# A change to a kernel

A Trainium2 kernel in Tile. Each change is traced through the code before it is run; then its result is given, and at the end why.

## The inputs

From the reference program:

~~~python
D_MODEL = 1024
BATCH = 1
SEQ = 256
DEPTH = 2
GRID_W = 64
CTX_LEN = 256
N_MIXERS = 2
HEAD_DIM = 64
DA_HEADS = D_MODEL // (2 * HEAD_DIM)
NA_HEADS = D_MODEL // HEAD_DIM
NA_WIN_ROWS = 8
NA_WIN_COLS = 16
D_FF = ((8 * D_MODEL + 3 * 256 - 1) // (3 * 256)) * 256
ROPE_THETA = 10000.0
Q_BLOCK = 128
EPS = 1e-6
DEPTH_2 = 1
D_CONV = D_MODEL
CONV_WIDTH = 3
MLA_HEADS = 8
QK_NOPE = 128
QK_ROPE = 64
V_HEAD = 128
Q_LORA = 256
KV_LORA = 128
MEM_LEN = 256
MEM_HEADS = 4
MEM_HEAD_DIM = D_MODEL // MEM_HEADS
N_EXPERTS = 16
EXPERT_FF = 1024
CAPACITY_FACTOR = 2
IN_COLS = 3 * D_CONV + Q_LORA + KV_LORA + QK_ROPE + 2 * D_MODEL
_drawn_inputs = setup_inputs
def setup_inputs(seed=0):
    out = dict(first_inputs(seed))
    for name, value in second_inputs(seed + 1).items():
        if name != "x":
            out[name + "_2"] = value
    return out
def setup_inputs(seed=0):
    import zlib
    import numpy as np
    out = dict(_drawn_inputs(seed))
    spreads = {}
    factors = {'norm_mix': 2.88,
     'da_lambda_q1': 4.303,
     'da_lambda_k1': 8.0,
     'da_subln': 3.575,
     'na_rpb': 8.0,
     'norm_mix_g_2': 2.962,
     'conv_b_2': 5.307,
     'q_norm_g_2': 8.0,
     'kv_norm_g_2': 8.0,
     'b_gate_2': 5.979,
     'norm_mem_g_2': 8.0,
     'norm_memkv_g_2': 8.0,
     'norm_moe_g_2': 3.894,
     'norm_final_g_2': 2.828}
    for name, (base, spread) in spreads.items():
        noise = np.random.default_rng([zlib.crc32(name.encode()), seed]).standard_normal(out[name].shape)
        drawn = base * np.exp(spread * noise) if base else spread * noise
        out[name] = __import__('jax').numpy.asarray(drawn.astype(out[name].dtype))
    for name, factor in factors.items():
        out[name] = (out[name] * factor).astype(out[name].dtype)
    return out
~~~

## The kernel

This version passes the check below. Parts that the changes do not touch are left out, as marked.

~~~python
from contextlib import ExitStack
import numpy as np
import concourse.bass as bass
import concourse.tile as tile
from concourse import mybir
F32 = mybir.dt.float32
BF16 = mybir.dt.bfloat16
F32R = mybir.dt.float32r
AF = mybir.ActivationFunctionType
ALU = mybir.AluOpType
AX = mybir.AxisListType
PSUM = bass.MemoryType.PSUM
DRAM = bass.MemoryType.DRAM
P = 128
D = 1024
KD = 8
FF = 2816
NB = FF // P
EPS = 1e-6
LAM_INIT = 0.8 - 0.6 * float(np.exp(-0.3 * 0))
# ... lines 21 to 27 stand in the diff
         ("da_subln", 1), ("norm_final_g_2", 8)]
_VOFF = {}
_n = 0
for _name, _r in _VECS:
    _VOFF[_name] = _n
    _n += _r
NVEC = _n
def _consts():
    f = np.float32
    ident = np.eye(P, dtype=f)
# ... lines 38 to 53 left out
    ones = np.ones((P, P), f)
# ... lines 55 to 59 left out
    slots = np.tile(np.arange(1, CAP + 1, dtype=f)[None, :], (P, 1))
    parts = [("ident", ident), ("ones", ones), ("tri", tri), ("slots", slots),
# ... lines 62 to 66 left out
    return np.ascontiguousarray(np.concatenate([a for _, a in parts], axis=1)), off
_CONST, _COFF = _consts()
_CCUT = (0, _COFF["cos"][0], _COFF["c2"][0], _CONST.shape[1])
def _bcast_rows(ap, n):
    return bass.AP(tensor=ap.tensor, offset=ap.offset, ap=[[0, P], [1, n]])
# ... lines 72 to 80 stand in the diff
        self.src, self.r0, self.nk, self.c0, self.ncol, self.uses, self.late = src, r0, nk, c0, ncol, uses, late
        self.view, self.item, self.ready = None, 0, 0.0
class _Item:
    def __init__(self, fn, raw=None, views=()):
        self.fn, self.raw, self.views, self.got, self.low, self.done = fn, raw, list(views), [], [], False
class _H:
    pass
def _body(tc, I, out, dbg=None):
    nc = tc.nc
    ctx = ExitStack()
    cnt = [0]
    def T(pool, shape, dt=F32, tag=None, bufs=None):
        cnt[0] += 1
        kw = {} if bufs is None else {"bufs": bufs}
        SZ[(pool.name, tag)] = (max(SZ.get((pool.name, tag), (0, 0))[0], int(np.prod(shape[1:])) * 4), bufs or pool.bufs)
        return pool.tile(shape, dt, tag=tag, name=f"{tag}_{cnt[0]}", **kw)
    def pool(stack, name, bufs=1, **kw):
        return stack.enter_context(tc.tile_pool(name=name, bufs=bufs, reuse_waits="tile", **kw))
    with ctx:
        ctx.enter_context(tc.manual_schedule())
        dram = ctx.enter_context(tc.tile_pool(name="dram", bufs=1, space=DRAM))
        cp = pool(ctx, "cp")
        small = pool(ctx, "small", 8)
        pss = ExitStack()
        ps_s = pool(pss, "ps_s", 2, space=PSUM)
        ps_po = pool(pss, "ps_po", 1, space=PSUM)
        PS = {"mm": pool(pss, "ps_mm", 3, space=PSUM), "t": pool(pss, "ps_t", 2, space=PSUM)}
# ... lines 108 to 113 left out
        h_l = T(cp, [P, KD, 256], tag="h_l")
        nc.gpsimd.memset(negh, -0.5)
        def C(name):
            a, b = _COFF[name]
            g = sum(a >= c for c in _CCUT[1:])
            return cst[g][:, a - _CCUT[g]:b - _CCUT[g]]
# ... lines 120 to 123 left out
        def copy_alt(dst, src):
            alt[0] += 1
            if alt[0] % 2:
                nc.scalar.activation(dst, src, AF.Copy)
            else:
                nc.vector.tensor_copy(dst, src)
        def tp_tile():
            return T(PS["t"], [P, 512], tag="tp")
        def mm_tile():
            return T(PS["mm"], [P, 512], tag="mm")
        def s_tile():
            return T(ps_s, [P, 512], tag="s")
# ... lines 136 to 140 left out
        W = {}
        clock = [0.0]
        later = []
        side = {"queue": [], "active": [], "done": 0, "since": 0, "acc": 0.0, "quantum": 1.0, "stagger": 3}
        def defer(us, fn):
            later.append((clock[0] + us, fn))
        def run_later(force=False):
            while True:
                due = [x for x in later if force or x[0] <= clock[0]]
# ... lines 150 to 199 left out
        state = {"load": 0, "live": 0, "busy": 0, "item": 0, "dma": 0.0, "late": 0, "hold": False, "strict": True, "used": 0}
        raws, lates = [], []
        extra_loads, spare = [], []
        drip = [0, 0]
        def add(fn, raw=None, views=()):
            it = _Item(fn, raw, views)
            if raw is not None:
                lst = lates if raw.late else raws
                if not lst or lst[-1] is not raw:
                    raw.item = len(items)
                    lst.append(raw)
            items.append(it)
            if drip[0] and raw is not None and not raw.late:
                drip[1] += 1
                if drip[1] % drip[0] == 0:
                    pour(1)
# ... lines 216 to 250 left out
        def split_next(it):
            rv = it.views[len(it.got)](it.raw.view)
# ... lines 253 to 259 left out
            def low():
                if low in it.low:
                    it.low.remove(low)
                    nc.vector.tensor_sub(lv, rv, hv.bitcast(F32))
                    it.raw.uses -= 1
                    if it.raw.uses == 0:
                        state["live"] -= 1
# ... lines 267 to 293 left out
        def mm3(ps, lhs, rhs, first, last):
            lh, ll = lhs
            rh, rl = rhs
            nc.tensor.matmul(ps, lh, rh, start=first, stop=False)
            nc.tensor.matmul(ps, lh, rl, start=False, stop=False)
            nc.tensor.matmul(ps, ll, rh, start=False, stop=last)
            spend(0.65 if ps.shape[1] > 256 else 0.33)
        class Op:
# ... lines 302 to 305 left out
            def pop(self):
                key, fn = self.steps.pop(0)
                self.todo.remove(key)
                fn()
            def need(self, k=None, s=None):
                while (self.nk if k is None else k + 1) > len(self.hi) and not self.todo:
                    clock[0] += 0.2
                    run_later()
                for i in sorted(self.owed):
                    if k is None or i <= k:
                        self.owed[i]()
                while self.todo if k is None else (s, k) in self.todo:
                    if self.steps:
                        self.pop()
# ... lines 320 to 322 left out
            def pace(self, us, step):
                def one():
                    if self.steps:
                        self.pop()
                        if self.steps:
                            defer(step, one)
                defer(us, one)
            def at(self, k, t0, n):
                return self.hi[k][:, t0:t0 + n], self.lo[k][:, t0:t0 + n]
        def add_B(src, r0, nk, c0, ncols, X, t0, nt, sink, first=False):
            def run(hls, m0, first=False):
                pss_ = [mm_tile() for _ in hls]
                segs = [(t, 256) for t in range(0, nt, 256)] if first else [(0, nt)]
                if not first:
                    X.need()
                for t, n in segs:
# ... lines 339 to 344 stand in the diff
                for j, ps in enumerate(pss_):
                    sink(m0 + j, ps[:, :nt])
            for cc in range(0, ncols, 256):
                raw = _Raw(src, r0, nk, c0 + cc, 256, 2)
                vs = [lambda v, j=j: v[:, :, j * P:(j + 1) * P] for j in range(2)]
                if first and cc == 0:
# ... lines 351 to 354 left out
        def add_A(src, r0, nk, c0, ncols, X, toks, sink):
            def run(hls, cc):
                X.need()
                for t in toks:
                    ps = mm_tile()
# ... lines 360 to 363 left out
            for cc in range(0, ncols, 256):
                vs = [lambda v, k0=k0: v[:, k0:min(k0 + 4, nk), :] for k0 in range(0, nk, 4)]
                add(lambda hls, cc=cc: run(hls, cc), _Raw(src, r0, nk, c0 + cc, 256, len(vs)), vs)
        def add_R(src, r0, nk, X, R, final, first=False):
            def run_first(hls, m0):
                n = 256 * len(R.streams)
                pss_ = [mm_tile() for _ in hls]
# ... lines 371 to 374 left out
                for j, ps in enumerate(pss_):
                    for s in range(len(R.streams)):
                        R.sink(m0 + j, s, ps[:, s * 256:s * 256 + 256], final)
            def run(hls, m0, segs, per, last):
                X.need()
                if last:
                    state["hold"] = True
                for gi, (t0, n) in enumerate(segs):
                    for j in range(len(hls) * per):
                        hv, lv = hls[j // per]
                        ps = tp_tile() if last and (j + gi) % 2 == 0 else mm_tile()
# ... lines 386 to 393 left out
            nt = 256 * len(R.streams)
# ... lines 395 to 407 left out
        def power(ms):
            r = T(small, list(ms.shape), tag=f"rstd{ms.shape[1]}", bufs=4)
            nc.gpsimd.tensor_tensor(r, ms, negh[:, :ms.shape[1]], ALU.pow)
            return r
        def mean_eps(ss, width, eps=EPS):
            ms = T(small, list(ss.shape), tag=f"ms{ss.shape[1]}", bufs=4)
            nc.vector.tensor_scalar(ms, ss, 1.0 / width, eps, ALU.mult, ALU.add)
            return ms
        def columns(pc, c, sqs, first=True, last=True):
            for i in range(2):
                for n, sq in enumerate(sqs):
                    nc.tensor.matmul(pc[:, c + i:c + i + 1], sq[:, i * P:(i + 1) * P], C("ones")[:, 0:1],
                                     start=(n == 0), stop=(n == len(sqs) - 1))
        def diagonals(r):
            dgs = []
            for i in range(2):
                dg = T(W["wk"], [P, P], tag="dg", bufs=2)
                nc.vector.tensor_scalar(dg, C("ident"), r[:, i:i + 1], None, ALU.mult)
# ... lines 426 to 429 left out
                nc.tensor.matmul(ps[:, i * P:(i + 1) * P], C("ones"), dg, start=True, stop=True)
# ... lines 431 to 456 left out
        def later_low(X, k, fn, us):
            def low():
                if X.owed.pop(k, None):
                    fn()
# ... lines 461 to 468 left out
        def direct(h, A, X, dst=None):
            def fn(k):
# ... lines 471 to 475 left out
                def low():
                    nc.vector.scalar_tensor_tensor(ol, h(k), A(k), oh.bitcast(F32), ALU.mult, ALU.subtract)
                    X.todo.remove((0, k))
# ... lines 479 to 490 left out
        class Residual:
# ... lines 492 to 514 left out
            def squares(self, m, s):
                hb = self.streams[s][:, m, :]
                for v in range(2 if self.scale2 else 1):
# ... lines 518 to 521 left out
                    else:
                        sq = T(W["wk"], [P, 256], tag="sq", bufs=4)
# ... lines 524 to 528 left out
            def finish(self, s):
# ... lines 530 to 559 left out
        MX = Op()
# ... lines 561 to 575 left out
                    nc.tensor.transpose(ps[:, t * P:(t + 1) * P], mem[:, t, k * P:(k + 1) * P], C("ident"))
# ... lines 577 to 596 left out
        def ada_steps(l, r):
            A = _H()
            def step(raw, k):
                if k == 0:
                    A.bt = T(wk, [P, 512], tag="adab")
                    nc.gpsimd.memset(A.bt, 0.0)
                    ab = I["ada_b"]
                    for j in range(4):
                        nc.gpsimd.dma_start(A.bt[32 * j:32 * j + 2, :], bass.AP(
                            tensor=ab.tensor, offset=ab.offset + l * 6144 + r * 2048 + j * 512,
                            ap=[[0, 2], [1, 512]]))
                    A.ps = mm_tile()
                for j in range(4):
                    nc.tensor.matmul(A.ps[32 * j:32 * j + 32, :], scT[:, k, :], raw[:, 0, j * 512:(j + 1) * 512],
                                     start=(k == 0), stop=(k == KD - 1))
                spend(0.9)
                if k == KD - 1:
                    A.row = A.bt
                    nc.vector.tensor_add(A.row, A.ps, A.bt)
                    defer(1.0, fin)
            def fin():
                pt = tp_tile()
                for s in range(4):
                    nc.tensor.transpose(pt[:, s * P:(s + 1) * P], A.row[:, s * P:(s + 1) * P], C("ident"))
                nc.vector.tensor_copy(
                    modT[:, l, r * 16:(r + 1) * 16, :].rearrange("p (j s) t -> p s j t", s=4),
                    pt.rearrange("p (s j t) -> p s j t", s=4, j=4)[:, :, :, 0:2])
            return [(lambda raw, k=k: step(raw, k), _Raw(I["ada_w"][l], k * P, 1, r * 2048, 2048, 1, True))
                    for k in range(KD)]
        bg = []
# ... lines 627 to 653 left out
        def start_x(s):
# ... lines 655 to 660 left out
            for i in range(2):
                dg = T(hidm, [P, P], tag="dg0", bufs=4)
                nc.vector.tensor_scalar(dg, C("ident"), r[:, i:i + 1], None, ALU.mult)
# ... lines 664 to 680 left out
        extra_loads.extend([lambda s=s: load_x(s) for s in (None, 0, 1)])
        add(start_mem)
        mk = [lambda c=c: add_B(wmkv, 0, KD, c, 256, MX, 0, 256, lambda m, ps: sink_mk(m + c // P, ps), first=True)
# ... lines 684 to 713 left out
        R = None
        for l in range(2):
# ... lines 716 to 754 left out
            def diff_unit(A, g, hh, qb):
                q_t, k_t, v_t = A.kv[g]
                at = A.at
                k0 = 0 if qb < 2 else 256
# ... lines 759 to 786 left out
                    nc.tensor.transpose(pt[:, kt * P:(kt + 1) * P], pp[:, kt * P:(kt + 1) * P], C("ident"))
# ... lines 788 to 791 left out
                po = T(ps_po, [P, 512], tag="po")
# ... lines 793 to 798 left out
                ss = T(small, [P, 1], tag="oss")
# ... lines 800 to 809 left out
                nc.tensor.transpose(pt2[:, :P], on, C("ident"))
                yield 1
                nc.scalar.activation(A.oT[:, 2 * g + hh, qb * P:(qb + 1) * P], pt2[:, :P], AF.Copy, scale=sub8)
            def neighbour_unit(A, g, pr, qb, share):
# ... lines 814 to 817 left out
                nm = T(small, [P, 2], tag="nm")
                sm = T(small, [P, 2], tag="sm")
                j0 = 2 - 2 * qb
                S = [s_tile() for _ in range(2)]
# ... lines 822 to 831 left out
                for a in range(2):
                    nc.scalar.activation(e[:, a, :], S[a], AF.Exp, bias=nm[:, a:a + 1], accum_out=sm[:, a:a + 1])
                yield 1
                r = T(small, [P, 2], tag="r")
                nc.vector.reciprocal(r, sm)
                for a in range(2):
                    nc.vector.tensor_scalar(e[:, a, :], e[:, a, :], r[:, a:a + 1], None, ALU.mult)
                yield 1
                for a in range(2):
                    pt = tp_tile()
                    for kt in range(4):
                        nc.tensor.transpose(pt[:, kt * P:(kt + 1) * P], e[:, a, kt * P:(kt + 1) * P], C("ident"))
                    yield 1
                    copy_alt(share.pT[:, a, :, qb * P:(qb + 1) * P], pt.rearrange("p (k q) -> p k q", k=4))
# ... lines 846 to 848 left out
                po = T(ps_po, [P, 512], tag="po")
                for kt in range(4):
                    for a in range(2):
                        c0 = (2 * pr + a) * 64
                        nc.tensor.matmul(po[64 * a:64 * a + 64, :256], v_t[:, kt, c0:c0 + 64],
                                         share.pT[:, a, kt, :], start=(kt == 0), stop=(kt == 3))
                yield 1
                copy_alt(A.oT[:, 2 * g + pr, :], po[:, :256])
            add(start_attn)
            if l == 1:
                bg += ada_steps(1, 2)
# ... lines 860 to 867 stand in the diff
                def start_group(g=g, A=A, NL=NL, l=l, base=base, per=per):
                    if g >= 2:
                        drain(base + per * (g - 1))
                    if l == 0:
                        A.kv[g] = (T(A.at, [P, 2, NL], tag="q"), T(A.at, [P, 2, 512], tag="k"),
# ... lines 873 to 877 left out
                def load_bias(g=g, A=A):
# ... lines 879 to 886 left out
                    nc.gpsimd.tensor_add(bv, bv, C("mask")[:, None, :].to_broadcast([P, 24, 64]))
                add(start_group)
                if l == 0:
                    add_B(wq, 0, KD, g * 256, 256, X, 0, 512,
                          lambda m, ps, g=g, A=A: rope(A, A.kv[g][0], m, ps, 0.125), first=(g == 0))
                    add_B(wq, 0, KD, D + g * 256, 256, X, 0, 512,
                          lambda m, ps, g=g, A=A: rope(A, A.kv[g][1], m, ps, 1.0))
                else:
                    add_B(wq, 0, KD, D + g * 256, 256, X, 0, 512,
                          lambda m, ps, g=g, A=A: copy_alt(A.kv[g][1][:, m, :], ps), first=(g == 0))
                    add(load_bias)
                    add_B(wq, 0, KD, g * 256, 256, X, 0, 256,
                          lambda m, ps, g=g, A=A: nc.scalar.activation(A.kv[g][0][:, m, :], ps, AF.Copy, scale=0.125))
                add_A(wq, 0, KD, 2 * D + g * 256, 256, X, range(4),
                      lambda c, t, ps, g=g, A=A: copy_alt(A.kv[g][2][:, t, :], ps))
                def queue_units(g=g, A=A, l=l):
                    run_later(True)
                    side["quantum"], side["stagger"] = PACE[l]
                    if l == 0:
                        for hh in range(2):
                            for qb in range(4):
                                side["queue"].append(diff_unit(A, g, hh, qb))
                    else:
                        for pr in range(2):
                            sh = _H()
                            for qb in range(2):
                                side["queue"].append(neighbour_unit(A, g, pr, qb, sh))
                add(queue_units)
            n_units[0] += 4 * per
            R = Residual(streams[:nst], lambda m, s, l=l: modT[:, l, 16 + m, s:s + 1])
            wo = I["da_wo"][0] if l == 0 else I["na_wo"][0]
            for k0, k1 in ((0, 6), (6, 8)):
                O = Op()
                def start_o(k0=k0, k1=k1, O=O, A=A, NL=NL, l=l, base=base, per=per):
                    if k0 == 0:
                        drain(base + per * 3)
                    else:
                        drain()
                    for k in range(k0, k1):
# ... lines 926 to 928 left out
                add_R(wo, k0 * P, k1 - k0, O, R, k1 == KD, k0 == 0)
            add(lambda A=A: A.ap.close())
            Fh = _H()
            X = Op(nst, width=NL)
            R.next = next_stage(l, 4, "norm_ffn", 24, X)
            def start_ffn(l=l, Fh=Fh):
                Fh.s = ExitStack()
                Fh.p = pool(Fh.s, f"hid{l}")
                if l == 0:
# ... lines 938 to 942 left out
                    defer(20, lambda: nc.gpsimd.memset(rep, 0.0))
                    for hh in range(16):
                        defer(24 + 3 * hh, lambda hh=hh: line(hh))
                    defer(80, lambda: nc.gpsimd.tensor_copy(rep[:, 1:8, :],
                                                            rep[:, 0:1, :].to_broadcast([112, 7, 128])))
                    for a in range(8):
                        defer(85 + 3 * a, lambda a=a: nc.gpsimd.dma_start(rpb_d[:, a * 8:(a + 1) * 8, :], rep))
            if l == 1:
                add(flush)
            add(start_ffn)
            wgu = I["ffn_w_gate_up"][l]
            wdn = I["ffn_w_down"][l]
# ... lines 955 to 961 stand in the diff
                Hd = Op(n=nf)
                def start_part(Hd=Hd, Fh=Fh, NL=NL, nf=nf):
                    hh_ = T(Fh.p, [P, KD, NL], F32R, tag="hhi")
                    hl_ = T(Fh.p, [P, KD, NL], F32R, tag="hlo")
                    Hd.t = hh_, hl_
                    Hd.sg = {}
# ... lines 968 to 970 left out
                for fp in range(0, nf, 2):
                    def sink_g(m, ps, fp=fp, Hd=Hd, Fh=Fh, NL=NL):
                        g = Hd.sg[fp + m] = T(Fh.p, [P, NL], tag="sg", bufs=3)
                        nc.scalar.activation(g, ps, AF.Silu)
                    def sink_u(m, ps, fp=fp, Hd=Hd):
                        f = fp + m
                        g = Hd.sg[f]
                        nc.vector.tensor_mul(g, g, ps)
                        def high():
                            nc.scalar.activation(hh_[:, f, :], g, AF.Copy)
                            Hd.hi.append(hh_[:, f, :])
                            Hd.lo.append(hl_[:, f, :])
                            later_low(Hd, f, lambda: nc.vector.tensor_sub(Hd.lo[f], g, Hd.hi[f].bitcast(F32)), 0.8)
                        hh_, hl_ = Hd.t
                        defer(0.5, high)
                    add_B(wgu, 0, KD, (f0 + fp) * P, 256, X, 0, NL, sink_g, first=(f0 == 0 and fp == 0))
                    add_B(wgu, 0, KD, FF + (f0 + fp) * P, 256, X, 0, NL, sink_u)
                add_R(wdn, f0 * P, nf, Hd, R, f0 + nf == NB, True)
            add(lambda Fh=Fh, l=l: (Fh.s.close() if l == 0 else None, dbg and dbg(nc, f"h{l}", h_l)))
        assert not bg
        drip[0] = 0
        win = I["w_in_2"][0]
        B2 = _H()
        X = Op(1)
        gg = T(small, [P, KD], tag="gg", bufs=1)
        def start_second():
            nc.vector.tensor_mul(gg, vec("norm_mix_g_2", 0, 8), vec("norm_final", 0, 8))
            B2.xs = ExitStack()
            xw = pool(B2.xs, "xw", 1, side="right")
# ... lines 1000 to 1002 left out
            R.ready = direct(lambda k: h_l[:, k, :], lambda k: gg[:, k:k + 1], X,
                             lambda k: (xt[:, k, 0], xt[:, k, 1]))
            B2.rest = None
# ... lines 1006 to 1026 left out
        R.next = next_second
        B2.start = start_second
# ... lines 1029 to 1053 left out
        MM, ew = _H(), {}
# ... lines 1055 to 1057 left out
        def sink_cq(m, ps, X_=CQ):
# ... lines 1059 to 1064 left out
            sq = sqs[name, k] = T(B2.cvp, [P, 256], tag="cvy")
# ... lines 1066 to 1078 left out
        def sink_ck(m, ps):
# ... lines 1080 to 1083 left out
            def fin():
                while B2.rest:
                    B2.rest.pop(0)()
                for name, n, dst in (("q_norm_g_2", 2, B2.rq), ("kv_norm_g_2", 1, B2.rk)):
                    ps = s_tile()
                    columns(ps, 256, [sqs[name, k] for k in range(n)])
                    ms = T(small, [P, 2], tag="msq", bufs=2)
# ... lines 1091 to 1114 left out
        raw = _Raw(win, 0, KD, 3 * D + 256, 192, 2)
# ... lines 1116 to 1172 left out
        raw = _Raw(I["w_ukv_2"][0], 0, 1, 0, 2048, 2)
        for hf in range(2):
            add(lambda hls, hf=hf: ukv_part(hls, hf), raw, [lambda v, hf=hf: v[:, :, hf * 1024:(hf + 1) * 1024]])
        def head_unit(pl, scores, scale, outs):
# ... lines 1177 to 1186 left out
            for a in range(2):
                nc.scalar.activation(e[:, a, :], S[:, a, :], AF.Exp, bias=nm[:, a:a + 1], scale=scale,
                                     accum_out=sm[:, a:a + 1])
# ... lines 1190 to 1204 left out
            for o in outs:
                po = T(ps_po, [P, 512], tag="po")
# ... lines 1207 to 1230 left out
        for mp in range(0, KD, 2):
# ... lines 1232 to 1235 left out
            def s_gc(m, ps, tl=tl, mp=mp):
# ... lines 1237 to 1242 left out
                f = mp + m
                def taps():
                    nc.scalar.activation(y, pr[:, 0:256], AF.Identity, scale=vec("conv_w_2", f),
                                         bias=vec("conv_b_2", f))
                    for w in (1, 2):
                        nc.vector.scalar_tensor_tensor(y, pr[:, w:w + 256], vec("conv_w_2", w * 8 + f), y,
                                                       ALU.mult, ALU.add)
                    nc.gpsimd.tensor_mul(y, y, B2.rB)
                defer(1.4, taps)
                tl["y", m] = y
            def s_gb(m, ps, tl=tl):
                y = tl["y", m]
                nc.vector.tensor_mul(y, y, ps)
                defer(0.5, lambda: split_x(y, 256, Z))
            add_B(win, 0, KD, mp * P, 256, X, 0, 256, s_xc)
            add_B(win, 0, KD, 2 * D + mp * P, 256, X, 0, 256, s_gc)
            add_B(win, 0, KD, D + mp * P, 256, X, 0, 256, s_gb)
        gates(3520, 0, "m1")
        add(lambda: B2.xs.close())
        add_B(I["w_conv_out_2"][0], 0, KD, 0, D, Z, 0, 256,
              lambda m, ps: nc.vector.tensor_mul(B2.m1[:, m, :], B2.m1[:, m, :], ps))
        def s_mla(m, ps):
# ... lines 1265 to 1267 left out
            defer(0.8, lambda: split_x(t, 256, Y))
        add(drain)
        add_B(I["w_mla_out_2"][0], 0, KD, 0, D, OM, 0, 256, s_mla)
        def start_mix():
            ew["x"] = pool(ctx, "ewX", 2, side="right")
            MM.x = [T(ew["x"], [P, KD, 256], F32R, tag="ew") for _ in range(2)]
# ... lines 1274 to 1277 left out
        R2.ready = direct(lambda k: h_l[:, k, :], lambda k: vec("norm_mem_g_2", k), XM,
                          lambda k: (MM.x[0][:, k, :], MM.x[1][:, k, :]))
        MM.rB = None
        def next_mem(s, ps, ss):
            def then():
                r = T(W["wk"], [P, 256], tag="rBm", bufs=1)
                nc.scalar.activation(r, ps[:, :256], AF.Copy, scale=1.0 / 16)
# ... lines 1285 to 1294 stand in the diff
                return
            name, e, q = order[ne[0]]
            n = ne[0]
# ... lines 1298 to 1316 stand in the diff
            nc.gpsimd.dma_start(MM.vm, vmem_d)
            MM.wr = T(W["wk"], [P, KD, 3, NE], tag="wr", bufs=1)
            nc.gpsimd.memset(MM.wr, 0.0)
            nc.gpsimd.dma_start(MM.wr[:, :, 1, :], I["w_router_2"][0].rearrange("(k p) e -> p k e", p=P))
            MM.qm = {}
            ew["e"] = pool(ctx, "ewE", N_EARLY, side="right")
            state["dma"] = max(state["dma"], clock[0]) + 6.3
            defer(SPARE[0], lambda: spare.extend([load_e] * N_EARLY))
        def sink_mq(hd, m, ps):
            if m == 0:
                MM.qm[hd] = T(MM.p, [P, 2, 256], tag="qm", bufs=2)
            while MM.rB is None:
                clock[0] += 0.3
                run_later()
            nc.vector.tensor_mul(MM.qm[hd][:, m, :], ps, MM.rB)
        add(start_mem_attn)
        for hd in range(4):
            add_B(I["w_mem_q_2"][0], 0, KD, hd * 256, 256, XM, 0, 256,
                  lambda m, ps, hd=hd: sink_mq(hd, m, ps),
                  first=(hd == 0))
            def queue_mem(hd=hd):
                if hd == 0:
                    OM.hi, OM.lo = [], []
                side["quantum"], side["stagger"] = PACE[3]
                def scores(S):
                    for qb in range(2):
                        for k in range(2):
                            nc.tensor.matmul(S[:, qb, :], MM.qm[hd][:, k, qb * P:(qb + 1) * P],
                                             MM.km[:, 2 * hd + k, :], start=(k == 0), stop=(k == 1))
# ... lines 1346 to 1356 stand in the diff
                    nc.tensor.matmul(MM.pl[:, :2 * NE], h_l[:, m, t * P:(t + 1) * P],
                                     MM.wr[:, m, 1 - t:3 - t].rearrange("p a e -> p (a e)"),
                                     start=(m == 0 and t == 0), stop=(m == KD - 1 and t == 1))
# ... lines 1360 to 1375 stand in the diff
                OM.need()
                O.hi, O.lo = OM.hi[k0:k1], OM.lo[k0:k1]
            add(start_mo)
            add_R(I["w_mem_out_2"][0], k0 * P, k1 - k0, O, R3, fin, k0 == 0)
        add(flush)
        run_items()
        if dbg:
            dbg(nc, "x3", h_l)
        while spare:
            spare.pop(0)()
# ... lines 1386 to 1405 stand in the diff
        mx = T(m0, [P, 2], tag="mx")
        nc.vector.tensor_reduce(mx, pl, AX.X, ALU.max, negate=True)
        nc.vector.tensor_mul(mx, mx, r)
        aff = T(m0, [P, 2, NE], tag="aff")
        sx = T(m0, [P, 2], tag="sx")
# ... lines 1411 to 1439 stand in the diff
        for t in range(2):
            nc.tensor.transpose(pm[:, t * NE:(t + 1) * NE], selT[:, t * P:(t + 1) * P], C("ident")[:NE, :NE])
        sel = T(m0, [P, 2, NE], tag="sel")
        nc.vector.tensor_copy(sel, pm[:, :2 * NE].rearrange("p (t e) -> p t e", t=2))
        pc = mm_tile()
# ... lines 1445 to 1451 stand in the diff
        HE = NE // 2
        def slots(h):
            for t in range(2):
# ... lines 1455 to 1463 stand in the diff
                    for src in (xnh, xnl):
                        nc.tensor.matmul(ps[:, :256], src[:, t, k * P:(k + 1) * P],
                                         S1[:, t, h * HE:(h + 1) * HE].rearrange("p e c -> p (e c)"),
                                         start=(i == 0), stop=(i == 3))
                        i += 1
                if k % 2:
                    nc.scalar.activation(xg[h][:, k, :], ps[:, :256], AF.Copy, scale=vec("norm_moe_g_2", k))
# ... lines 1471 to 1533 stand in the diff
                    nc.tensor.matmul(py[32 * g:32 * g + 32, :256],
# ... lines 1535 to 1572 stand in the diff
    lam = np.concatenate([np.asarray(inputs[n], np.float32).reshape(1, 64) for n in (
        "da_lambda_q1", "da_lambda_k1", "da_lambda_q2", "da_lambda_k2")], axis=1)
    return np.ascontiguousarray(np.concatenate([np.concatenate(rows, axis=0).T,
                                                np.broadcast_to(lam, (P, 256))], axis=1))
_INS = ['x', 'c', 'ctx', 'c_ctx', 'ada_w', 'ada_b', 'norm_mix', 'norm_ffn', 'da_wqkv', 'da_lambda_q1',
# ... lines 1578 to 1581 left out
        'w_mem_out_2', 'norm_moe_g_2', 'w_router_2', 'w_exp_gate_2', 'w_exp_up_2', 'w_exp_down_2',
        'norm_final_g_2']
def kernel(**inputs):
# ... lines 1585 to 1594 left out
    out = nc.dram_tensor("out_0_dram", (1, 256, D), F32, kind="ExternalOutput").ap()
# ... lines 1596 to 1599 left out
~~~

## The check

Each version is built for the chip and then run in the instruction-level simulator with its race detector on. The run must end, and the outputs must be finite and agree with the reference within bounds. A version can fail by a data race, a semaphore race, a deadlock, NaN or inf, wrong values, a read of memory that it has not written, or a refusal by the build. The simulator fills memory that was never written with NaN and refuses most reads of bytes that still belong to an earlier tile. Tile gives a tile its slot at its first write; tiles of one tag take their slots in the order in which the code first writes them, while other ready work may be reordered; a deadlock over slots is found when the kernel is built. The race detector takes semaphore waits and drains, with what follows from them, as order. Queue order serves between TensorE's matmuls and transposes, except in the row-tile case below; on another engine it does not order a compute instruction's write after an earlier compute instruction's read, whatever the distance. It also counts as data races, when nothing orders them, two engines on one PSUM bank and 32-partition quadrant, reads included; two matmuls from different row tiles of one tiling mode into one bank and quadrant; and two Pool instructions in which different Q7 cores both read or both write the same 16 partitions, the cores being counted from each operand's start partition. A wait on an engine's compute instruction covers its earlier compute instructions. Most reads of SBUF or PSUM bytes last written under another tensor's name are refused, padding included.

## Change 1, to the kernel above

~~~diff
--- before.py
+++ after.py
@@ -21,7 +21,7 @@
 NE = 16
 CAP = 32
 N_RAW, N_ADA, N_SPLIT = 3, 2, 4
-N_EARLY, N_LATE = 7, (2, 4)
+N_EARLY, N_LATE = 8, (1, 4)
 _VECS = [("norm_mix", 16), ("norm_ffn", 16), ("norm_final", 8), ("norm_mix_g_2", 8),
          ("conv_w_2", 24), ("conv_b_2", 8), ("q_norm_g_2", 2), ("kv_norm_g_2", 1),
          ("b_gate_2", 16), ("norm_mem_g_2", 8), ("norm_memkv_g_2", 8), ("norm_moe_g_2", 8),
@@ -72,9 +72,10 @@
 DBG = [0]
 SZ = {}
 HOLD = 1.6
+HK = 5
 SPARE = [4.0, 6.0]
 FIN = 6.0
-DRIP = [6, 4]
+DRIP = [3, 4]
 PACE = [(1.25, 3), (1.4, 3), (1.2, 4), (0.7, 5)]
 class _Raw:
     def __init__(self, src, r0, nk, c0, ncol, uses, late=False):
@@ -339,6 +340,8 @@
                     for k in range(nk):
                         if first:
                             X.need(k, (t0 + t) // 256)
+                            if t + n == nt and k == HK:
+                                state["hold"] = False
                         for ps, (hv, lv) in zip(pss_, hls):
                             mm3(ps[:, t:t + n], (hv[:, k, :], lv[:, k, :]), X.at(k, t0 + t, n), k == 0, k == nk - 1)
                 state["hold"] = False
@@ -860,8 +863,8 @@
                 drip[0] = DRIP[1]
             if l == 0:
                 add(flush)
-                drip[0] = 1
-                bg += ada_steps(0, 1) + ada_steps(0, 2) + ada_steps(1, 0)
+                drip[0] = 2
+                bg += ada_steps(0, 1) + ada_steps(0, 2)
             base = n_units[0]
             per = 8 if l == 0 else 4
             for g in range(4):
@@ -955,7 +958,7 @@
             R = Residual(streams[:nst], lambda m, s, l=l: modT[:, l, 40 + m, s:s + 1],
                          (lambda m: vec("norm_final", m)) if l else None)
             if l == 0:
-                bg += ada_steps(1, 1)
+                bg += ada_steps(1, 0) + ada_steps(1, 1)
                 drip[0] = DRIP[0]
             for f0 in range(0, NB, 8):
                 nf = min(8, NB - f0)
@@ -1285,10 +1288,12 @@
                 MM.rB = r
             scale_chain(ps, ss[0], D, then)
         R2.next = next_mem
-        early = []
-        rest = ["x"] * 2 + ["p"] * 3 + ["b"] * N_LATE[1] + ["a"] * N_LATE[0] + ["h"]
+        early = {}
+        rest = ["x"] + ["m"] * N_LATE[1] + ["p"] * 3 + ["a"] * N_LATE[0] + ["h"]
         first = ["e"] * N_EARLY + rest
-        cycle = ["e"] * 4 + ["l"] + ["e"] * (N_EARLY - 4) + rest
+        cycle = ["e"] * 4 + ["x"] + ["e"] * (N_EARLY - 4) + rest
+        first += ["g", "k"] + cycle
+        cycle += ["l", "l"]
         ne = [0]
         def load_e():
             if ne[0] == len(order):
@@ -1298,19 +1303,21 @@
             ne[0] += 1
             k = first[n] if n < len(first) else cycle[(n - len(first)) % len(cycle)]
             down = name == "w_exp_down_2"
-            raw = T(ew[k], [P, KD, 256] if down else [P, 2, D], tag={"l": "ewl", "h": "h_l"}.get(k, "ew"))
+            raw = T(ew[k], [P, KD, 256] if down else [P, 2, D], tag={"l": "ewl", "h": "h_l", "g": "xg1"}.get(k, "ew"), bufs=2 if k == "l" else None)
             state["dma"] += 2.9
             src = I[name][0, e]
             src = src[:, q * 256:(q + 1) * 256] if down else src[q * 256:(q + 1) * 256, :]
-            nc.sync.dma_start(raw, src.rearrange("(k p) c -> p k c", p=P))
-            early.append(raw)
+            (nc.gpsimd if n < N_EARLY else nc.sync).dma_start(raw, src.rearrange("(k p) c -> p k c", p=P))
+            early[name, e, q] = raw
         order = [(n, e, q) for e in range(NE) for n in ("w_exp_gate_2", "w_exp_up_2", "w_exp_down_2")
                  for q in range(4)]
+        order.insert(first.index("k"), order.pop(3))
         def start_mem_attn():
             if dbg:
                 dbg(nc, "x2", h_l)
             B2.ss.close()
-            mp_ = MM.p = pool(B2.s, "mp")
+            MM.s = ExitStack()
+            mp_ = MM.p = pool(MM.s, "mp")
             MM.km = T(mp_, [P, 8, 256], tag="km")
             MM.vm = T(mp_, [P, 2, D], tag="vm")
             nc.gpsimd.dma_start(MM.km, kmem_d)
@@ -1346,11 +1353,26 @@
                 side["queue"].append(head_unit(MM.p, scores, 1.0, [
                     lambda kt, d2=d2: MM.vm[:, kt, hd * 256 + d2 * P:hd * 256 + (d2 + 1) * P] for d2 in range(2)]))
             add(queue_mem)
-        add(lambda: spare.extend([load_e] * 2))
+        add(lambda: spare.append(load_e))
         R3 = Residual(streams[:1])
         MO = _H()
+        turned = []
+        h_t = None
+        def turn(ps, k, t):
+            nc.tensor.transpose(ps[:, k % 4 * P:k % 4 * P + P], h_l[:, k, t * P:(t + 1) * P], C("ident"))
         def logit(m):
             def go():
+                nonlocal h_t
+                if h_t is None:
+                    h_t = T(ew["x"], [P, 2, D], tag="ew")
+                if m % 4 == 3 and not turned:
+                    for t in range(2):
+                        ps = s_tile()
+                        for k in range(4):
+                            turn(ps, k, t)
+                        turned.append(ps)
+                    defer(0.8, lambda: (nc.scalar.activation(h_t[:, 0, :512], turned[0], AF.Copy),
+                                        nc.vector.tensor_copy(h_t[:, 1, :512], turned[1])))
                 if m == 0:
                     MM.pl = T(ps_po, [P, 512], tag="po")
                 for t in range(2):
@@ -1360,16 +1382,35 @@
             if m == 0:
                 nc.vector.tensor_mul(MM.wr[:, :, 1, :], MM.wr[:, :, 1, :], vec("norm_moe_g_2", 0, 8)[:, :, None].to_broadcast([P, KD, NE]))
             defer(0.6, go)
+            if m == KD - 2:
+                defer(0.9, first_sums)
         R3.each = logit
-        def next_moe(s, ps, ss):
-            MO.r = power(mean_eps(ss[0], D))
-        R3.next = next_moe
+        sums = []
+        def column(i, sq, **kw):
+            nc.tensor.matmul(sums[i][:, 0:1], sq[:, i * P:(i + 1) * P], C("ones")[:, 0:1], **kw)
+        def first_sums():
+            acc, sq = R3.acc[0, 0], R3.sq[0, 0][0]
+            sums.extend(mm_tile() for _ in range(2))
+            for i in range(2):
+                column(i, acc, start=True, stop=False)
+                column(i, sq, start=False, stop=False)
+        def last_sums(s):
+            ms = T(small, [P, 2], tag="ms2", bufs=4)
+            for i in range(2):
+                column(i, R3.sq[0, 0][1], start=False, stop=True)
+            for i in range(2):
+                nc.vector.tensor_scalar(ms[:, i:i + 1], sums[i][:, 0:1], 1.0 / D, EPS, ALU.mult, ALU.add)
+            MO.r = power(ms)
+        R3.finish = last_sums
         for k0, k1 in ((0, 6), (6, 8)):
             fin = k1 == KD
             O = Op()
             def start_mo(O=O, k0=k0, k1=k1, fin=fin):
                 if fin:
                     drain()
+                    MM.s.close()
+                    ew["m"] = pool(ctx, "ewM", N_LATE[1], side="right")
+                    spare.extend([load_e] * N_LATE[1])
                 else:
                     while len(OM.hi) < k1:
                         tick()
@@ -1386,20 +1427,19 @@
         B2.s.close()
         rings.close()
         ew["p"] = pool(ctx, "ewP", 3)
-        m0 = ew["l"] = pool(ctx, "m0")
-        mk = pool(ctx, "mk", 2)
+        m0 = ew["l"] = ew["g"] = pool(ctx, "m0")
         ew["a"] = pool(ctx, "ewA", N_LATE[0])
-        ew["b"] = pool(ctx, "ewB", N_LATE[1])
+        mk_s = ExitStack()
+        ew["k"] = pool(mk_s, "ewK")
         ew["h"] = cp
-        for _ in range(3 + sum(N_LATE)):
+        for _ in range(3 + N_LATE[0]):
             load_e()
-        turned = []
-        for c in range(2):
-            for t in range(2):
-                ps = s_tile() if c else tp_tile()
-                for k in range(4):
-                    nc.tensor.transpose(ps[:, k * P:(k + 1) * P], h_l[:, c * 4 + k, t * P:(t + 1) * P], C("ident"))
-                turned.append((c, t, ps))
+        pst = []
+        for t in range(2):
+            ps = tp_tile()
+            for k in range(4, 8):
+                turn(ps, k, t)
+            pst.append(ps)
         load_e()
         r = MO.r
         pl = MM.pl[:, :2 * NE].rearrange("p (t e) -> p t e", t=2)
@@ -1411,29 +1451,41 @@
         for t in range(2):
             nc.scalar.activation(aff[:, t, :], pl[:, t, :], AF.Exp, scale=r[:, t:t + 1],
                                  bias=mx[:, t:t + 1], accum_out=sx[:, t:t + 1])
-        xnh = T(m0, [P, 2, D], F32R, tag="xnh")
-        xnl = T(m0, [P, 2, D], F32R, tag="ewl")
-        def high(c, t, ps):
-            nc.scalar.activation(xnh[:, t, c * 512:(c + 1) * 512], ps, AF.Copy, scale=r[:, t:t + 1])
-        def low(c, t, ps):
-            s = slice(c * 512, c * 512 + 512)
-            nc.vector.scalar_tensor_tensor(xnl[:, t, s], ps, r[:, t:t + 1], xnh[:, t, s].bitcast(F32),
-                                           ALU.mult, ALU.subtract)
-        for x in turned:
-            high(*x)
+        nc.scalar.activation(h_t[:, 0, 512:], pst[0], AF.Copy)
+        nc.vector.tensor_copy(h_t[:, 1, 512:], pst[1])
         nc.vector.reciprocal(sx, sx)
         nc.vector.tensor_mul(aff, aff, sx[:, :, None].to_broadcast([P, 2, NE]))
         pa = mm_tile()
         for t in range(2):
             nc.tensor.transpose(pa[:NE, t * P:(t + 1) * P], aff[:, t, :], C("ident"))
-        low(*turned[0])
         wkA = T(m0, [NE, 256], tag="wkA")
-        nc.vector.tensor_copy(wkA, pa[:NE, :256])
+        xg = [T(m0, [P, KD, 256], tag="xg0"), None]
+        xnh = T(m0, [P, 2, D], F32R, tag="ewl", bufs=2)
+        xnl = T(m0, [P, 2, D], F32R, tag="ewl", bufs=2)
+        for c in range(2):
+            for t in range(2):
+                s = slice(c * 512, c * 512 + 512)
+                x = xg[0][:, 4 * c + 2 * t:4 * c + 2 * t + 2, :].rearrange("p k n -> p (k n)")
+                nc.scalar.activation(x, h_t[:, t, s], AF.Copy, scale=r[:, t:t + 1])
+                nc.scalar.activation(xnh[:, t, s], x, AF.Copy)
+                nc.gpsimd.tensor_sub(xnl[:, t, s], x, xnh[:, t, s].bitcast(F32))
+        pss.close()
+        PS["mm"] = pool(ctx, "pe_mm", 3, space=PSUM)
+        PS["t"] = pool(ctx, "pe_t", 1, space=PSUM)
+        ps_o = pool(ctx, "pe_o", 1, space=PSUM)
+        po = [T(ps_o, [P, 2, 512], tag=f"po{c}") for c in range(2)]
+        def seed(c, t):
+            nc.tensor.matmul(po[c][:, t], C("ident"), h_t[:, t, c * 512:(c + 1) * 512], start=True, stop=False)
+        seed(0, 0)
+        seed(0, 1)
+        seed(1, 0)
         assert CAP == 4 * 8
+        left = pa[:NE, :256]
         for _ in range(4):
             m8 = T(m0, [NE, 8], tag="m8", bufs=2)
-            nc.vector.max(m8, wkA)
-            nc.vector.match_replace(wkA, m8, wkA, -1.0)
+            nc.vector.max(m8, left)
+            nc.vector.match_replace(wkA, m8, left, -1.0)
+            left = wkA
         selT = T(m0, [NE, 256], tag="selT")
         nc.vector.tensor_scalar(selT, wkA, 0.0, None, ALU.is_lt)
         pm = mm_tile()
@@ -1445,7 +1497,6 @@
         nc.tensor.matmul(pc[:, 0:NE], C("tri"), sel[:, 0, :], start=True, stop=True)
         nc.tensor.matmul(pc[:, NE:2 * NE], C("ones"), sel[:, 0, :], start=True, stop=False)
         nc.tensor.matmul(pc[:, NE:2 * NE], C("tri"), sel[:, 1, :], start=False, stop=True)
-        low(*turned[1])
         slot = T(m0, [P, 2, NE], tag="slot")
         nc.vector.tensor_mul(slot, sel, pc[:, :2 * NE].rearrange("p (t e) -> p t e", t=2))
         S1 = T(m0, [P, 2, NE, CAP], F32R, tag="S1")
@@ -1455,9 +1506,10 @@
                 nc.vector.tensor_tensor(S1[:, t, h * HE:(h + 1) * HE],
                                   slot[:, t, h * HE:(h + 1) * HE, None].to_broadcast([P, HE, CAP]),
                                   C("slots")[:, None, :].to_broadcast([P, HE, CAP]), ALU.is_equal)
-        xg = [T(m0, [P, KD, 256], tag=f"xg{h}") for h in range(2)]
-        def gather(h):
-            for k in range(KD):
+        for _ in range(2):
+            load_e()
+        def gather(h, k0=0, k1=KD):
+            for k in range(k0, k1):
                 ps = mm_tile()
                 i = 0
                 for t in range(2):
@@ -1471,63 +1523,70 @@
                 else:
                     nc.vector.tensor_scalar(xg[h][:, k, :], ps[:, :256], vec("norm_moe_g_2", k), None, ALU.mult)
         slots(0)
-        low(*turned[2])
-        low(*turned[3])
-        gather(0)
-        slots(1)
-        def product(ps, lhs):
+        def product(ps, lhs, name, e, first=False):
             for q in range(4):
-                rv = early.pop(0)
+                if first and q:
+                    gather(0, 2 * q, 2 * q + 2)
+                rv = early.pop((name, e, q))
                 for kk in range(2):
                     k = 2 * q + kk
                     for j in range(4):
                         nc.tensor.matmul(ps[32 * j:32 * j + 32, :256], lhs(k), rv[:, kk, j * 256:(j + 1) * 256],
                                          start=(k == 0), stop=(k == KD - 1))
                 load_e()
-        def ends(c):
-            s = slice(c * 512, c * 512 + 512)
-            nc.vector.tensor_mul(h_t[:, :, s], po[c],
-                                 gout[:, None, s].to_broadcast([P, 2, 512]))
+        def scatter(e, c, sgT, yh, yl):
+            last = e == NE - 1
+            for y in (yh, yl):
+                for t in range(2):
+                    nc.tensor.matmul(po[c // 2][:, t, c % 2 * 256:c % 2 * 256 + 256], sgT[:, t * P:(t + 1) * P], y,
+                                     start=False, stop=(last and c % 2 == 1 and y is yl))
+            if last and c % 2:
+                for t in range(2):
+                    sq = T(mk, [P, 512], BF16, tag="ea")
+                    nc.scalar.activation(sq, po[c // 2][:, t], AF.Square, accum_out=ss[:, t, c // 2:c // 2 + 1])
+        due = None
+        gather(0, 0, 2)
         for e in range(NE):
             def token(k):
                 return xg[e // HE][:, k, e % HE * CAP:(e % HE + 1) * CAP]
+            if e == 2:
+                xg[1] = T(m0, [P, KD, 256], tag="xg1")
+                gather(1)
             ps = mm_tile()
-            product(ps, token)
+            product(ps, token, "w_exp_gate_2", e, e == 0)
+            if e == 0:
+                mk_s.close()
+                mk = pool(ctx, "mk", 2)
             a = T(mk, [P, 256], tag="ea")
             nc.scalar.activation(a, ps[:, :256], AF.Silu)
             if e == 0:
-                gather(1)
-                h_t = T(m0, [P, 2, D], tag="xnh")
-                for c, t, ps in turned:
-                    copy_alt(h_t[:, t, c * 512:(c + 1) * 512], ps)
-                pss.close()
-                PS["mm"] = pool(ctx, "pe_mm", 3, space=PSUM)
-                PS["t"] = pool(ctx, "pe_t", 1, space=PSUM)
-                ps_o = pool(ctx, "pe_o", 1, space=PSUM)
-                po = [T(ps_o, [P, 2, 512], tag=f"po{c}") for c in range(2)]
-                for c, t, _ in turned:
-                    nc.tensor.matmul(po[c][:, t], C("ident"),
-                                     h_t[:, t, c * 512:(c + 1) * 512], start=True, stop=False)
-                load_e()
+                seed(1, 1)
             ps = mm_tile()
-            product(ps, token)
+            product(ps, token, "w_exp_up_2", e)
+            if e == 0:
+                slots(1)
             nc.vector.tensor_mul(a, a, ps[:, :256])
+            if e == NE - 1:
+                o_t = T(m0, [P, 2, D], tag="xg1")
             pt = tp_tile()
             for c in range(2):
                 nc.tensor.transpose(pt[:, c * P:(c + 1) * P], a[:, c * P:(c + 1) * P], C("ident"))
             aT = T(mk, [P, 2, P], tag="eaT")
             copy_alt(aT, pt[:, :256].rearrange("p (c q) -> p c q", c=2))
             sg = T(mk, [P, 2, 4, CAP], tag="esg", bufs=1)
-            for t in range(2):
-                nc.vector.tensor_scalar(sg[:, t], S1[:, t, e, None, :].bitcast(F32).to_broadcast([P, 4, CAP]),
-                                        aff[:, t, e:e + 1], None, ALU.mult)
+            nc.vector.tensor_copy(sg, S1[:, :, e, None, :].bitcast(F32).to_broadcast([P, 2, 4, CAP]))
+            sg = sg.rearrange("p t j c -> p t (j c)")
             pg = tp_tile()
             for t in range(2):
-                nc.tensor.transpose(pg[:, t * P:(t + 1) * P], sg[:, t].rearrange("p j c -> p (j c)"), C("ident"))
-            sgT = T(mk, [P, 256], tag="sgT", bufs=1)
+                nc.tensor.transpose(pg[:, t * P:(t + 1) * P], sg[:, t], C("ident"))
+            for t in range(2):
+                nc.tensor.matmul(pg[:, 256:257], sg[:, t], aff[:, t, e:e + 1], start=(t == 0), stop=(t == 1))
+            sgT = T(mk, [P, 256], F32R, tag="sgT")
             copy_alt(sgT, pg[:, :256])
+            wsl = T(mk, [P, 1], tag="wsl")
+            nc.vector.tensor_copy(wsl, pg[:, 256:257])
             for c in range(4):
-                rv = early.pop(0)
+                rv = early.pop(("w_exp_down_2", e, c))
                 py = mm_tile()
                 for k in range(KD):
                     g = k % 4
@@ -1535,38 +1594,33 @@
                                      aT[:, k % 2, (k // 2) * 32:(k // 2) * 32 + 32],
                                      rv[:, k, :], start=(k < 4), stop=(k >= 4))
                 load_e()
-                y = T(mk, [P, 256], tag="ey")
-                if e < NE - 1:
-                    copy_alt(y, py[:, :256])
-                else:
-                    nc.vector.tensor_copy(y, py[:, :256])
-                    if c == 3:
-                        ends(0)
-                for t in range(2):
-                    nc.tensor.matmul(po[c // 2][:, t, c % 2 * 256:c % 2 * 256 + 256], sgT[:, t * P:(t + 1) * P], y,
-                                     start=False, stop=(e == NE - 1 and c % 2 == 1))
-                if e == NE - 1 and c % 2:
-                    sq = T(m0, [P, 2, 512], tag="xg1")
-                    for t in range(2):
-                        nc.scalar.activation(sq[:, t], po[c // 2][:, t], AF.Square, accum_out=ss[:, t, c // 2:c // 2 + 1])
+                yh = T(mk, [P, 256], F32R, tag="eyh")
+                nc.scalar.activation(yh, py[:, :256], AF.Copy, scale=wsl)
+                yl = T(mk, [P, 256], F32R, tag="eyl")
+                nc.vector.scalar_tensor_tensor(yl, py[:, :256], wsl, yh.bitcast(F32), ALU.mult, ALU.subtract)
+                if due:
+                    scatter(*due)
+                due = (e, c, sgT, yh, yl)
             if e == NE - 2:
                 gout = T(m0, [P, D], tag="xg0")
                 for c in range(2):
                     ps = mm_tile()
                     for k in range(4):
-                        dg = T(mk, [P, P], tag="dgo")
+                        dg = T(mk, [P, P], tag="ea")
                         nc.vector.tensor_scalar(dg, C("ident"), vec("norm_final_g_2", c * 4 + k), None, ALU.mult)
                         nc.tensor.matmul(ps[:, k * P:(k + 1) * P], C("ones"), dg, start=True, stop=True)
                     nc.scalar.activation(gout[:, c * 512:(c + 1) * 512], ps, AF.Copy)
                 ss = T(small, [P, 2, 2], tag="ss4", bufs=1)
+        nc.vector.tensor_mul(o_t[:, :, :512], po[0], gout[:, None, :512].to_broadcast([P, 2, 512]))
+        scatter(*due)
         ssum = T(small, [P, 2], tag="ss2")
         nc.vector.tensor_reduce(ssum, ss, AX.X, ALU.add)
         rs = power(mean_eps(ssum, D))
         for t in range(2):
-            nc.scalar.activation(h_t[:, t, :512], h_t[:, t, :512], AF.Copy, scale=rs[:, t:t + 1])
-            nc.vector.scalar_tensor_tensor(h_t[:, t, 512:], po[1][:, t], rs[:, t:t + 1],
+            nc.scalar.activation(o_t[:, t, :512], o_t[:, t, :512], AF.Copy, scale=rs[:, t:t + 1])
+            nc.vector.scalar_tensor_tensor(o_t[:, t, 512:], po[1][:, t], rs[:, t:t + 1],
                                            gout[:, 512:], ALU.mult, ALU.mult)
-            nc.sync.dma_start(out[0, t * P:(t + 1) * P, :], h_t[:, t, :])
+            nc.sync.dma_start(out[0, t * P:(t + 1) * P, :], o_t[:, t, :])
 def _vecs(inputs):
     rows = [np.asarray(inputs[n], np.float32).reshape(-1, P) for n, _ in _VECS]
     rows += [np.asarray(inputs[n], np.float32).reshape(8, P) for n in ("c", "c_ctx")]
~~~

### Trace

**Step 1. Hunks in order.**
- `N_EARLY, N_LATE = 8, (1, 4)` alters the weight slots; `HK` clears `state["hold"]` earlier; `DRIP[0]`, `drip[0] = 2` and the move of `ada_steps(1, 0)` alter pacing of the `ada_w` loads.
- `load_e`: pools `m`, `g` (tag `xg1`), `k`; `early` becomes a dict; `order.insert(...)` moves one item; loads below 8 go on `nc.gpsimd`.
- `mp` moves to `MM.s`, closed in the last `start_mo`; `ewM` opens on the right.
- `h_t` comes from `ew["x"]`; half the transposes move into `logit`; `first_sums`/`last_sums` replace `R3.next`.
- Tail: `pss.close()` moves earlier; `pa` is read directly as `left`; `xnh`/`xnl` share tag `ewl`; `gather` is split; `scatter` runs one chunk late with F32R high and low parts; `wsl` carries the gate; `o_t` is the output.

**Step 2. Load order.** `first` begins with 8 `e`, then x, four m, three p, a, h (index 17), g (18), k (19). `order.pop(3)` removes expert 0's gate quarter 3 and inserts it at 19. So n0–2 are gate q0–2, n3–6 up, n7–10 down, n11–14 expert 1's gate, n15–18 its up, n19 gate q3 of expert 0, n20–23 expert 1's down. Calls before the first product: 8 + 1 + 4 through `spare`, 4 for p and a, 1 for h, 2 after `slots` is defined, making 20. Every key popped in the first product is loaded; `early.pop((name, e, q))` removes the dependence on list order.

**Step 3. Slots in the first cycle.** Use i loads n(20+i). n20–22 take the e slots of n0–2. n23 follows n19, which was in `ewK`, so its e slot becomes free only with n3, the next product read. n24 (x) can take `h_t`'s slot, whose last reader is `seed(1, 1)`, issued before the up product. n25–28 follow n4–7, n29 follows n8 in x, n30–33 follow the four m, n34–36 the p, n37 the a, n38 the h. The second cycle starts at n39, after n18 in `xg1`; it wants n20's slot, read next. Thus n39–57 each stand one read early, until the two `l` entries n58 and n59 widen the ring. Does that deadlock? The waiting instruction is a `nc.sync` DMA; the tensor reads that free the slot use weights already loaded and do not wait on that DMA. There is no cycle.

**Step 4. Shared tags.** `xg[1]` is first written at e == 2. The `xg1` load n18 is read by expert 1's up product, so it is finished. `o_t` takes that slot at its first write, after the last `token` read. `ewl` has two slots, `xnh` and `xnl`, last read by `gather(1)` at e == 2; n58 is issued at use 38, in expert 3. `h_l` is reloaded only after the `turn` calls for k 4–7.

**Step 5. `pa` after `pss.close()`.** The transposes into `pa` and the definition of `left` refer to the old `mm` pool. `pss.close()` and three of the seeds precede `nc.vector.max(m8, left)` in program order. Five old pools hold 2+1+3+2 = 8 banks; the new ones take 3+1+4 = 8, so some new tile covers `pa`'s bank, perhaps `po[0]`. Can `seed(0, 0)` overwrite it before the read? A tile's release depends on all its accessors, and releases are generated after tracing, so the first `max` and `match_replace` belong to it. The seed then waits for VectorE. VectorE needs only `pa`, already transposed; it needs nothing from a seed. On this reading there is neither overwrite nor cycle. It remains the least comfortable spot, since whether a closed pool still accepts an access is not printed.

**Step 6. Operands there.** `max` and `match_replace` take one PSUM tensor; the first replace writes all of `wkA` before `left = wkA`. PSUM reads by VectorE are legal. GpSimd's `tensor_sub` uses only `xg[0]`, `xnh` and `xnl`, all SBUF. `xg[0]` as scratch covers indices 0, 2, 4, 6, two rows of 256 each, the full tile; `gather` overwrites it after tracked reads.

**Step 7. `pg` bank.** Two transposes fill columns 0–255, then `start=(t == 0)` at column 256 clears written bits, not data, as the Trainium skill's PSUM page states. Nothing accumulates on the transposes afterwards. `wsl` is the sum over tokens of one-hot times `aff`, the slot's gate, repeated for four row groups; scaling `py` by it before the one-hot scatter equals the former `sg` scaling.

**Step 8. `scatter`.** Each `po[c][:, t]` is one 512-column bank, seeded with start. The first scatter comes after `seed(1, 1)`. `eyh`, `eyl` and `sgT` have two slots and one chunk of delay: the third write of `eyh` and `eyl` waits for the first scatter. Last trip: c = 1 of expert 15 is scattered during c = 2, followed by Square of `po[0]`; `o_t`'s first half reads `po[0]` next, and c = 3 is scattered after it into `po[1]`. `ss` exists from e == 14. `gather(0, 2q, 2q+2)` writes the rows before `token` reads them.

**Step 9. `h_t` and sums.** `go` at m == 3 transposes final rows 0–3 into two `s` tiles, copied 0.8 later; the flush precedes the tail. `sums` holds two of three `mm` banks, each with its own start, and frees them after `last_sums`. How `R3.acc` and `R3.sq` are filled stands in omitted lines.

**Step 10. Pacing and closing.** Eight steps every 4 adds in layer 1 and 16 every 2 in layer 0 need the same 32; 8 every 6 and 16 every 3 both need 48. `MM.s.close()` follows `drain()`; whether a deferred split still reads `mp` is in omitted lines. SBUF: e and x grow 8 KiB, m replaces b, a shrinks 8; `mk` grows about 2 KiB and does not stand beside `ewK`. The total cannot be formed.

**Step 11. Weighing.** No fault is certain from the printed lines. The riskiest new access is `nc.vector.max(m8, left)` after `pss.close()`; `left = pa[:NE, :256]` keeps it an access of the old tile, whose release covers all accessors. If it fails, a refusal over a closed pool or a stale read is likeliest. The forecast is a pass, with moderate confidence.

Verdict before the run: it passes the check (chance of passing: 60 in 100).

### Result

The version read memory that it had not written, or went out of bounds.

~~~text
RuntimeError: Attempt to read data for sbuf tensor modT_3_79 (id: 8) accessed memory that's uninitialized
~~~

## Trying a fix

The message says that a read of `modT_3_79` met unwritten bytes; it names no index. `modT` is filled 16 rows at a time by `fin`, which `step` defers at `k == KD - 1`. The change replaced `drip[0] = 1` with `drip[0] = 2` in layer 0, so the 16 steps of `ada_steps(0, 1) + ada_steps(0, 2)` need about 32 counted adds instead of 16. Step 10 equates this with layer 1's 32, but neither the counter's phase nor the first reader is the same. The eight steps of `(0, 2)` now end about 16 adds later, likely after the attention projection's finish, where the stage made by `next_stage(l, 4, "norm_ffn", 24, X)` likely reads rows 32 to 39. A repair must write both blocks before that stage. Pouring at every add does so and leaves `ada_steps(1, 0)` in its new place.

~~~diff
--- before.py
+++ after.py
@@ -864,5 +864,5 @@
             if l == 0:
                 add(flush)
-                drip[0] = 2
+                drip[0] = 1
                 bg += ada_steps(0, 1) + ada_steps(0, 2)
             base = n_units[0]
~~~

The sixteen layer 0 steps again occupy the first sixteen counted adds, as in the passing kernel, so rows 16 to 47 are written before the feed-forward stage. `ada_steps(1, 0)` comes first in the feed-forward part and needs about 24 adds. Pool sizes do not change. The remaining risk is a second fault that this one hid: the read of `pa` after `pss.close()`, or the order of the weight loads. Chance of passing: 63 in 100.

The patched version passed the check.

The run confirms that pouring at every add writes `modT` before its readers, a cure by earlier issue in the program. It does not show which rows were read unwritten: rows 32 to 39 and the place of that read are guesses at left-out lines. The patch gives up the slower pour in layer 0's attention; the move of `ada_steps(1, 0)` and `DRIP = [3, 4]` stay. It was not run on a chip.

## Why change 1 failed

The rule is that each block of 16 rows needs its eighth step, and then the deferred `fin`, before the first reader of that block; a total met by the end is not enough. `add` pours one step for every `drip[0]` weight items, after appending the item. Before the change one step per item put all of layer 0's blocks early: 8 items for `ada_steps(0, 1)`, 16 for `ada_steps(0, 2)`.

The four groups make 12 calls of `add_B` or `add_A`; how many items a call of `add_B` adds stands in omitted lines. At one item each, `drip[0] = 2` gives about six steps before the first `wo` item, so even `ada_steps(0, 1)` would likely be late. At two, it may be in time, and `ada_steps(0, 2)`, queued behind it, is then the likelier late one. Steps left over from it would also push back `ada_steps(1, 0)`, so the run does not settle which block was read too early.

On a chip the multiply would take whatever SBUF held there, and the code gives wrong gates or feed-forward factors: harm, though not run.

The trace in hindsight. Step 10 went wrong in what it drew from "Eight steps every 4 adds in layer 1 and 16 every 2 in layer 0 need the same 32". The arithmetic holds, but it compared layer 0 with layer 1, not with the unchanged code, where 24 steps at `drip[0] = 1` need 24 items and the first 16 only 16. It also counted totals and never asked where the first read of each block stands. The printed loop `for g in range(4)` with its three calls showed that the margin was at least in doubt. Step 1 was right that the hunk alters pacing, but nothing after it asked what that pacing has to guarantee. Step 11's riskiest access, the read of `pa` after `pss.close()`, was not the fault; the patched version has the same lines and passes. Step 10's "e and x grow 8 KiB" is loose: only `e` gains a slot in the printed lines. Step 5's "Five old pools" is a slip: four are printed, and its sum 2+1+3+2 has four terms.

To carry over. When a change slows a background stream that fills a shared table, count how many steps are issued before the first consumer of each region, not only whether all are issued by the end.
